# A change to a kernel

A Trainium2 kernel in Tile. Each change is traced through the code before it is run; then its result is given, and at the end why.

## The inputs

From the reference program:

~~~python
D_MODEL = 1024
BATCH = 1
SEQ = 1024
DEPTH = 2
GRID_W = 64
CTX_LEN = 256
N_MIXERS = 2
EPS = 1e-6
RET_HEADS = 4
RET_DK = 256
RET_DV = 512
RET_QK = RET_HEADS * RET_DK
RET_V = RET_HEADS * RET_DV
RET_IN = 2 * RET_QK + 2 * RET_V
RET_CHUNK = 128
ROPE_BASE = 10000.0
LRU_WIDTH = 1280
LRU_BLOCKS = 10
LRU_BW = LRU_WIDTH // LRU_BLOCKS
CONV_W = 4
LRU_C = 8.0
N_RET = (DEPTH + 1) // 2
N_LRU = DEPTH // 2
kernel_name = "hybrid_retention_rglru_prefix_dit"
_drawn_inputs = setup_inputs
def setup_inputs(seed: int = 0) -> dict:
    key = jax.random.key(seed)
    ks = jax.random.split(key, 24)
    f32 = jnp.float32
    nrm = lambda k, shape, s: jax.random.normal(k, shape, f32) * s
    x = nrm(ks[0], (BATCH, SEQ, D_MODEL), 1.0)
    c = nrm(ks[1], (BATCH, D_MODEL), 1.0)
    ctx = nrm(ks[2], (BATCH, CTX_LEN, D_MODEL), 1.0)
    c_ctx = nrm(ks[3], (D_MODEL,), 1.0)
    mod_w = nrm(ks[4], (DEPTH, D_MODEL, 3 * D_MODEL), D_MODEL ** -0.5)
    mod_b = nrm(ks[5], (DEPTH, 3 * D_MODEL), 0.02)
    norm_pre = 1.0 + nrm(ks[6], (DEPTH, D_MODEL), 0.02)
    norm_post = 1.0 + nrm(ks[7], (DEPTH, D_MODEL), 0.02)
    ret_w_in = nrm(ks[8], (N_RET, D_MODEL, RET_IN), D_MODEL ** -0.5)
    base = jnp.log1p(-(2.0 ** (-5.0 - jnp.arange(RET_HEADS, dtype=f32))))
    ret_log_decay = base * (1.0 + nrm(ks[9], (N_RET, 2, RET_HEADS), 0.1))
    ret_gn = 1.0 + nrm(ks[10], (N_RET, RET_V), 0.02)
    ret_w_out = nrm(ks[11], (N_RET, RET_V, D_MODEL), RET_V ** -0.5)
    lru_w_in = nrm(ks[12], (N_LRU, D_MODEL, 2 * LRU_WIDTH), D_MODEL ** -0.5)
    lru_conv_w = nrm(ks[13], (N_LRU, CONV_W, LRU_WIDTH), CONV_W ** -0.5)
    lru_conv_b = nrm(ks[14], (N_LRU, LRU_WIDTH), 0.01)
    lru_w_a = nrm(ks[15], (N_LRU, 2, LRU_BLOCKS, LRU_BW, LRU_BW), LRU_BW ** -0.5)
    lru_b_a = nrm(ks[16], (N_LRU, 2, LRU_WIDTH), 0.01)
    lru_w_x = nrm(ks[17], (N_LRU, 2, LRU_BLOCKS, LRU_BW, LRU_BW), LRU_BW ** -0.5)
    lru_b_x = nrm(ks[18], (N_LRU, 2, LRU_WIDTH), 0.01)
    a_pow_c = jax.random.uniform(ks[19], (N_LRU, 2, LRU_WIDTH), f32, 0.9, 0.999)
    a_base = a_pow_c ** (1.0 / LRU_C)
    lru_lambda = jnp.log(a_base) - jnp.log1p(-a_base)
    lru_w_out = nrm(ks[20], (N_LRU, LRU_WIDTH, D_MODEL), LRU_WIDTH ** -0.5)
    return {"x": x, "c": c, "ctx": ctx, "c_ctx": c_ctx,
            "mod_w": mod_w, "mod_b": mod_b, "norm_pre": norm_pre, "norm_post": norm_post,
            "ret_w_in": ret_w_in, "ret_log_decay": ret_log_decay, "ret_gn": ret_gn, "ret_w_out": ret_w_out,
            "lru_w_in": lru_w_in, "lru_conv_w": lru_conv_w, "lru_conv_b": lru_conv_b,
            "lru_w_a": lru_w_a, "lru_b_a": lru_b_a, "lru_w_x": lru_w_x, "lru_b_x": lru_b_x,
            "lru_lambda": lru_lambda, "lru_w_out": lru_w_out}
def setup_inputs(seed=0):
    import zlib
    import numpy as np
    out = dict(_drawn_inputs(seed))
    spreads = {}
    factors = {'norm_pre': 2.705,
     'norm_post': 4.145,
     'ret_gn': 15.896,
     'lru_conv_b': 5.751,
     'lru_b_a': 64.0,
     'lru_b_x': 46.96}
    for name, (base, spread) in spreads.items():
        noise = np.random.default_rng([zlib.crc32(name.encode()), seed]).standard_normal(out[name].shape)
        drawn = base * np.exp(spread * noise) if base else spread * noise
        out[name] = __import__('jax').numpy.asarray(drawn.astype(out[name].dtype))
    for name, factor in factors.items():
        out[name] = (out[name] * factor).astype(out[name].dtype)
    return out
~~~

## The kernel

This version passes the check below. Parts that the changes do not touch are left out, as marked.

~~~python
from contextlib import ExitStack
import numpy as np
import concourse.bass as bass
import concourse.tile as tile
from concourse import mybir
from concourse._compat import with_exitstack
F = mybir.dt.float32
R = mybir.dt.float32r
BF = mybir.dt.bfloat16
AF = mybir.ActivationFunctionType
ALU = mybir.AluOpType
PSUM = bass.MemoryType.PSUM
DRAM = bass.MemoryType.DRAM
P = 128
D = 1024
KT = D // P
SEQ = 1024
CTX = 256
NTOK = SEQ + CTX
H = 4
DK = 256
DV = 512
# ... lines 23 to 25 left out
GAP = 4
XW = SEQ + GAP + CTX
# ... lines 28 to 48 left out
def hybrid_kernel(ctx: ExitStack, tc: tile.TileContext, x, cx, cst, rope, par, rows, ldec,
                  mod0, modw, wru, wro, wlx, wlg, wgt, wlo, out):
    nc = tc.nc
    V, A, G, T, S = nc.vector, nc.scalar, nc.gpsimd, nc.tensor, nc.sync
# ... lines 53 to 60 left out
    bigp = pool("big")
    def big(shape, dt, name):
        return bigp.tile(shape, dt, tag="big", name=name, bufs=NBIG)
# ... lines 64 to 86 left out
    def rms_rstd(ss):
        V.tensor_scalar(ss, ss, 1.0 / D, EPS, ALU.mult, ALU.add)
        A.activation(ss, ss, AF.Sqrt)
        V.reciprocal(ss, ss)
    GN = (512, 512, 256)
    class Tokens:
# ... lines 93 to 95 left out
        def alloc(self, g, ctx_tile=big):
            for i in range(2):
                if g == 2:
                    self.t[g, i] = ctx_tile([P, KT, C], R, f"{self.name}c{i}")
                else:
                    for a in range(2):
                        self.t[g, a, i] = big([P, 4, 512], R, f"{self.name}{g}{a}{i}")
        def at(self, i, g, k, n=1):
# ... lines 104 to 111 left out
    def w1_load(h, u, raw=None, pair=None):
        if raw is None:
            raw = wp.tile([P, D], F, tag="raw", name="raw", bufs=2)
# ... lines 115 to 121 left out
        raw, wh, wl = (t[:, lo:hi] for t in w)
# ... lines 123 to 137 left out
    cs = epa.tile([P, 2, SEQ], F, name="cs")
# ... lines 139 to 142 left out
    def pbank(name, bufs=6):
# ... lines 144 to 152 left out
    def squares(xts, junk, ss, js):
        for j in js:
            A.activation(junk(), xts[j], AF.Square, accum_out=ss[:, j:j + 1])
    def norm_x(xts, ss):
        rms_rstd(ss[:, 0:len(xts)])
        for j, xt in enumerate(xts):
            if j == 3:
                A.activation(xt, xt, AF.Copy, scale=ss[:, j:j + 1])
            else:
                V.tensor_scalar(xt, xt, ss[:, j:j + 1], None, ALU.mult)
# ... lines 163 to 165 left out
    def modulate(src, dst, g, k, on_y, on_l):
# ... lines 167 to 172 left out
        else:
            V.tensor_scalar(dst, src, gain, shift, ALU.mult, ALU.add)
# ... lines 175 to 191 left out
    def mod_mul(acc, mw):
        for kt in range(KT):
# ... lines 194 to 196 left out
            else:
                V.scalar_tensor_tensor(o, mw[:, kt, :], a, o, ALU.mult, ALU.add)
        V.tensor_tensor(acc[:, 0, :], acc[:, 0, :], acc[:, 1, :], ALU.add)
# ... lines 200 to 203 left out
    V.scalar_tensor_tensor(npg, prm[:, V_SC:V_SC + KT], 1.0, prm[:, V_NP:V_NP + KT], ALU.add, ALU.mult)
# ... lines 205 to 208 left out
    xT = [big([P, 4, 512], F, f"xT{a}") for a in range(2)]
    raws = [big([P, 2, D], F, f"raws{a}") for a in range(2)]
# ... lines 211 to 275 left out
    split_a(4, on=V)
# ... lines 277 to 290 left out
    for k in range(2, KT):
# ... lines 292 to 294 left out
        if k == 5:
            xts = load_x(1, sp_x)
            w6 = w1_load(0, 9, None, big([P, 2, D], R, "un9"))
# ... lines 298 to 320 left out
    start_order.close()
# ... lines 322 to 346 left out
    with ExitStack() as st:
        ep = None
        def mod_vec(layer, kind, vecs):
            accs = [ep.tile([P, D], F, tag=f"acc{w}", name="acc") for w in vecs]
            for k in range(KT):
                mw = ep.tile([P, D], F, tag="mwl", name="mwl", bufs=2)
                S.dma_start(mw, modw[layer, k * P:(k + 1) * P, kind * D:(kind + 1) * D])
                for w, acc in zip(vecs, accs):
                    if k == 0:
                        V.tensor_scalar(acc, mw, act[:, k, w:w + 1], None, ALU.mult)
                    else:
                        V.scalar_tensor_tensor(acc, mw, act[:, k, w:w + 1], acc, ALU.mult, ALU.add)
            return accs
        def mod_sum(layer, kind, vecs, accs):
            for w, acc in zip(vecs, accs):
                if kind == 2:
                    dst = ep.tile([P, D], F, tag="mwl", name="dst", bufs=2)
                    S.dma_start(dst, rows[2 + layer:3 + layer, :].rearrange("o d -> (o d)").partition_broadcast(P))
                    for n in range(2):
                        ps = psa.tile([P, 512], F, tag="md", name="ps_m")
                        T.matmul(ps, ones, acc[:, n * 512:(n + 1) * 512], start=True, stop=True)
                        V.tensor_tensor(dst[:, n * 512:(n + 1) * 512], ps, dst[:, n * 512:(n + 1) * 512], ALU.add)
# ... lines 369 to 371 left out
                else:
                    dst = gm(layer, w, 1 - kind)
                    bias = (V_SC if kind else V_SH) + layer * KT
                    for a in range(2):
# ... lines 376 to 379 left out
                        V.tensor_tensor(dst[:, 4 * a:4 * a + 4], ps.rearrange("p (b c) -> p b c", c=P)[:, :, 0],
                                        prm[:, bias + 4 * a:bias + 4 * a + 4], ALU.add)
                    if kind == 1:
                        V.scalar_tensor_tensor(dst, dst, 1.0, prm[:, V_NP + layer * KT:V_NP + (layer + 1) * KT],
                                               ALU.add, ALU.mult)
        def decays():
# ... lines 386 to 392 left out
            for h in range(H):
# ... lines 394 to 396 left out
                V.scalar_tensor_tensor(m, ct[:, 0], lf, m, ALU.mult, ALU.add)
                A.activation(m, m, AF.Exp)
                G.tensor_tensor(m, m, ct[:, 2], ALU.add)
# ... lines 400 to 404 left out
        def rates():
# ... lines 406 to 410 left out
            V.tensor_scalar(s, e, 2.0, None, ALU.add)
# ... lines 412 to 414 left out
            V.tensor_scalar(r, z, 1.0 / 19, 1.0 / 17, ALU.mult, ALU.add)
            for n in (15, 13, 11, 9, 7, 5, 3, 1):
                V.tensor_tensor(r, r, z, ALU.mult)
                V.tensor_scalar(r, r, 1.0 / n, None, ALU.add)
            V.tensor_tensor(r, r, s, ALU.mult)
            V.tensor_scalar(s, lam, -1.0, 0.0, ALU.mult, ALU.max)
            V.scalar_tensor_tensor(r, r, 2.0, s, ALU.mult, ALU.add)
# ... lines 422 to 433 left out
        def finish_kq(h, g, kq, pse):
# ... lines 435 to 448 left out
            G.tensor_tensor(o2[:, 1], r[1, 0], r[0, 1], ALU.add)
# ... lines 450 to 497 left out
        st0.close()
# ... lines 499 to 534 left out
    epa_st.close()
# ... lines 536 to 538 left out
    ra = pool("retA", p2, side="right")
    def big2(shape, dt, name):
        return b2p.tile(shape, dt, tag="big2", name=name, bufs=2)
    def raw2(name, src):
        raw = ra.tile([P, 2, C], F, tag="raw2", name=name, bufs=3)
        S.dma_start(raw, src)
        return raw
    def raw4(name):
        return ra.tile([P, D], F, tag="raw4", name=name, bufs=2)
    def raw_v(h, c):
        raw = raw4("vraw").rearrange("p (a b) -> p a b", a=2)
        S.dma_start(raw, dv[h][c])
        return raw
    def load_v(h, c, raw=None):
        raw = raw_v(h, c) if raw is None else raw
        vh = ra.tile([P, 2, DV], R, tag="vh", name="vh", bufs=2)
        vl = ra.tile([P, 2, DV], R, tag="vl", name="vl", bufs=2)
# ... lines 556 to 564 left out
    def load_q(h, c, raw=None):
        return split_qk(ra, raw2("qraw", dq[h][c]) if raw is None else raw, "q", 2)
    def load_kd(h, d, c, raw=None):
        if raw is None:
            raw = raw2("ktraw", dkt[h][c])
        kd = (ra if d else rc).tile([P, 2, 2, DK], R, tag="kd", name="kd")
        kh, kl = kd[:, 0], kd[:, 1]
# ... lines 572 to 577 left out
    def state_half(bank, h, d, st_, e, kk, vv):
# ... lines 579 to 586 left out
        else:
            V.scalar_tensor_tensor(st_["t"][:, e, :], st_["t"][:, e, :], cd[:, h, d:d + 1], ps, ALU.mult, ALU.add)
# ... lines 589 to 619 left out
    def back_step(bank, h, i):
        c = BC[i]
        if c:
            qq = bq.pop((h, i))
            for qt in range(2):
                ps = q_state(bank, qq, spB[h], qt)
                o = ra.tile([P, DV], F, tag="opart", name="opart", bufs=8)
# ... lines 627 to 634 left out
    def gate_pieces():
        for u in range(4):
            w = w1_unit(3, 8 + u)
            for g in range(3):
                g_piece(ra, 3, u, g, w, "raw2", 3)
                yield
    rc = None
    class Step:
        pass
    def fwd_load(h, c, raws=(None, None)):
        s = Step()
        s.h, s.c = h, c
        raw = raw2("kraw", dk[h][c]) if raws[0] is None else raws[0]
        if (h, c) == (0, 0):
            kk = ra.tile([P, 2, 2, C], R, tag="kd", name="kT")
        else:
            kk = rc.tile([P, 2, 2, C], R, name="kT")
        A.activation(kk[:, 0], raw, AF.Copy)
        split_l(G, kk[:, 1], raw, kk[:, 0])
        s.kT = kk[:, 0], kk[:, 1]
        s.q = load_q(h, c, raws[1])
        if raws[0] is None:
            s.v = load_v(h, c)
        return s
    back_load(0, 0)
    pieces = gate_pieces()
    for i, n in enumerate((3, 3, 3, 3)):
        if i == 3:
            cur = fwd_load(0, 0)
        for _ in range(n):
            next(pieces)
        back_step(pbank, 0, i)
        back_load(0, i + 1)
    psa_st.close()
    p1.close()
    p2l = ExitStack()
    rd = pool("retD", p2, side="right")
    rc = pool("retC", p2l)
    p2s = ExitStack()
    pa_st = ExitStack()
    psa2 = pool("ps_a", pa_st, PSUM)
    psm = pool("ps_m", p2s, PSUM)
    psy = pool("ps_y", p2s, PSUM)
    def bank_m(name):
        return psm.tile([P, 512], F, tag="m", name=name, bufs=4)
    def bank_a(name):
        return psa2.tile([P, 512], F, tag="a", name=name, bufs=2)
    def bank_y(name):
        return psy.tile([P, 512], F, tag="y", name=name, bufs=2)
    yac, wo = {}, {}
    h2 = Tokens("h2")
    def raw_wo(h, k, raw=None):
        raw = raw4("woraw") if raw is None else raw
        S.dma_start(raw, wro[(4 * h + k) * P:(4 * h + k + 1) * P, :])
        return raw
    def load_wo(h, k, raw=None):
        raw = raw_wo(h, k) if raw is None else raw
        w = big([P, 2, D], R, "wo")
        gn = prm[:, V_GN + 4 * h + k:V_GN + 4 * h + k + 1]
        A.activation(w[:, 0, :], raw, AF.Copy, scale=gn)
        V.scalar_tensor_tensor(w[:, 1, :], raw, gn, w[:, 0, :].bitcast(F), ALU.mult, ALU.subtract)
        wo[h, k] = w
    def out_proj(s, qt, later=False):
        oh, ol = s.og[qt]
        t = 2 * s.c + qt
        pys = [bank_y("py") for _ in range(2)]
        for k in range(4):
            w = wo[s.h, k]
            for i, (o_, w_) in enumerate(((oh, 0), (oh, 1), (ol, 0))):
                for n in range(2):
                    T.matmul(pys[n], o_[:, k, :], w[:, w_, n * 512:(n + 1) * 512],
                             start=k == 0 and i == 0, stop=k == 3 and i == 2)
        def add():
            for n in range(2):
                dst = yac[s.c][:, qt, n * 512:(n + 1) * 512]
                if s.h == 0:
                    A.activation(dst, pys[n], AF.Copy)
                else:
                    V.tensor_tensor(dst, pys[n], dst, ALU.add)
        if later:
            return add
        add()
    gn = [None]
    class Finish:
# ... lines 719 to 725 stand in the diff
            S.dma_start(self.xt, cx[t * P:(t + 1) * P, :] if t < 2 else x[(t - 2) * P:(t - 1) * P, :])
        def load_gate(self):
            t = self.t
            if t in (0, 2):
                gn[0] = rd.tile([P, D], F, tag="gn", name="gn")
                S.dma_start(gn[0], dgn[0 if t else 1].rearrange("o d -> (o d)").partition_broadcast(P))
        def square(self, i):
            junk = rd.tile([P, D], BF, tag="t2", name="junk", bufs=4)
            A.activation(junk, self.y, AF.Square, accum_out=self.ss[:, i:i + 1])
        def root(self, i):
            ss = self.ss[:, i:i + 1]
            V.tensor_scalar(ss, ss, 1.0 / D, EPS, ALU.mult, ALU.add)
            A.activation(ss, ss, AF.Sqrt)
        def gate(self):
            ss = self.ss[:, 0:1]
            V.reciprocal(ss, ss)
            V.scalar_tensor_tensor(self.y, self.y, ss, gn[0], ALU.mult, ALU.mult)
            G.tensor_tensor(self.y, self.y, self.xt, ALU.add)
        def store(self):
            if self.t >= 2:
                G.dma_start(dx1[self.t - 2], self.y)
        def norm(self, xn):
            ss = self.ss[:, 1:2]
            V.reciprocal(ss, ss)
            for lo, o in zip(range(0, D, D // len(xn)), xn):
                A.activation(o, self.y[:, lo:lo + D // len(xn)], AF.Copy, scale=ss)
    def convert(c, xn, ks=range(0, KT, 2), lo_on=(V, G)):
        which = int(c == 0)
        g, lo = (2, 0) if c == 0 else divmod((c - 1) * C, 512)
        if lo == 0 and ks[0] == 0:
            h2.alloc(g, big2)
        for k in ks:
            ps = bank_a("xnT").rearrange("p (a b) -> p a b", a=2)
            y = rd.tile([P, 512], F, tag="t2", name="y", bufs=4).rearrange("p (a b) -> p a b", a=2)
            for a in range(2):
                for j in range(2):
                    m, o = divmod(k + a, KT // len(xn[j]))
                    T.transpose(ps[:, a, j * P:(j + 1) * P], xn[j][m][:, o * P:(o + 1) * P], ident)
            for a in range(2):
                gain, shift = (gm(1, which, i)[:, k + a:k + a + 1] for i in range(2))
                if a:
                    A.activation(y[:, a, :], ps[:, a, :], AF.Identity, bias=shift, scale=gain)
                else:
                    V.tensor_scalar(y[:, a, :], ps[:, a, :], gain, shift, ALU.mult, ALU.add)
            h_ = h2.at(0, g, k, 2)[:, :, lo:lo + C]
            l_ = h2.at(1, g, k, 2)[:, :, lo:lo + C]
            A.activation(h_, y, AF.Copy)
            split_l(lo_on[k // 2 % 2], l_, y, h_)
    def in_v(j):
        return ra.tile([P, D], F, tag=("vh", "vl")[j], name="xnl", bufs=2)
    seq = [(h, c) for h in range(H) for c in range(5)]
    for k in range(4):
        load_wo(0, k)
    prev = None
    mask = None
    def load_mask(h):
        m = rc.tile([P, 2 * C], F, tag="mask", name="mask")
        S.dma_start(m, dmask[h].rearrange("p a b -> p (a b)"))
        return m
    def scores(s, between=None):
        ps = bank_a("sc")
        for kt in range(2):
            n = 0
            for e in range(2):
                for a, b in ((0, 0), (0, 1), (1, 0)):
                    T.matmul(ps[:, kt * C:(kt + 1) * C], s.kT[a][:, e, kt * P:(kt + 1) * P], s.q[b][:, e, :],
                             start=n == 0, stop=n == 5)
                    n += 1
        sf = rd.tile([P, 2 * C], F, tag="t2", name="sf", bufs=4)
        sh = rc.tile([P, 2 * C], R, tag="sch", name="sch")
        sl = rc.tile([P, 2 * C], R, tag="scl", name="scl")
        V.tensor_tensor(sf, ps, mask, ALU.mult)
        A.activation(sh, sf, AF.Copy)
        if between:
            between()
        split_l(V, sl, sf, sh)
        s.sc = (sh, sl)
    def from_state(s):
        for qt in range(2):
            pf = q_state(bank_m, s.q, spF[s.h], qt)
            op = opart[s.h, s.c, qt]
            V.scalar_tensor_tensor(op, pf, qdec(s.h, 0, qt), op, ALU.mult, ALU.add)
# ... lines 808 to 810 left out
    def within(s, qt):
# ... lines 812 to 817 left out
                n += 1
        if s.c:
            op = opart.pop((s.h, s.c, qt))
            V.tensor_tensor(op, o, op, ALU.add)
        else:
            op = rd.tile([P, DV], F, tag="t2", name="o0", bufs=4)
            V.tensor_copy(op, o)
        s.os.append(op)
    def stats(s, qt):
        if qt == 0:
            s.mv = rd.tile([P, 2, 2], F, tag="mv", name="mv", bufs=3)
        bs = rd.tile([P, 6], F, tag="bs", name="bs", bufs=3)
        V.bn_stats(bs, s.os[qt])
        V.bn_aggr(s.mv[:, qt], bs)
    def root(s):
        s.rs = rd.tile([P, 2, 2], F, tag="rs", name="rs", bufs=3)
        V.tensor_scalar(s.rs[:, :, 0], s.mv[:, :, 1], EPS, None, ALU.add)
        A.activation(s.rs[:, :, 0], s.rs[:, :, 0], AF.Sqrt)
    def group_norm(s):
        rs = s.rs
        V.reciprocal(rs[:, :, 0], rs[:, :, 0])
        V.scalar_tensor_tensor(rs[:, :, 1], s.mv[:, :, 0], -1.0, rs[:, :, 0], ALU.mult, ALU.mult)
        for qt in range(2):
            A.activation(s.os[qt], s.os[qt], AF.Identity, bias=rs[:, qt, 1:2], scale=rs[:, qt, 0:1])
    def gated(s):
        s.og, ogs = [], []
        for qt in range(2):
            pt_ = bank_a("ogT").rearrange("p (a b) -> p a b", a=4)
            for k in range(4):
                T.transpose(pt_[:, k, :], s.os[qt][:, k * P:(k + 1) * P], ident)
            og = rd.tile([P, 4, P], F, tag="t2", name="og", bufs=4)
            V.tensor_tensor(og, pt_, s.sg[:, :, qt * P:(qt + 1) * P], ALU.mult)
            oh = rd.tile([P, 4, P], R, tag="oh", name="oh", bufs=2)
            A.activation(oh, og, AF.Copy)
            ogs.append((oh, og))
        for oh, og in ogs:
            ol = rd.tile([P, 4, P], R, tag="ol", name="ol", bufs=2)
            split_l(V, ol, og, oh)
            s.og.append((oh, ol))
    for si, (h, c) in enumerate(seq[:-5]):
        s = cur
        s.os = []
        if c == 0:
            mask = load_mask(h)
        if h == 0:
            yac[c] = big([P, 2, D], F, "yac")
        if c == 0:
            back_load(h + 1, 0)
        scores(s)
        if si == 0:
            back_step(bank_m, 0, 4)
        if c:
            from_state(s)
        if prev is not None:
            out_proj(prev, 0)
        if c < 4:
            kd = load_kd(h, 0, c)
            sF = state_of(stF, h)
        load_sg(s)
        for qt in range(2):
            within(s, qt)
            if c < 4:
                state_half(bank_m, h, 0, sF, qt, kd, s.v)
        for qt in range(2):
            stats(s, qt)
        root(s)
        group_norm(s)
        if c < 4:
            spF[h] = state_split(sF["t"], 0)
        if prev is not None:
            out_proj(prev, 1)
        if c == 0 and h:
            for k in range(4):
                load_wo(h, k)
        back_step(bank_m, h + 1, c)
        if c < 4:
            back_load(h + 1, c + 1)
        cur = fwd_load(*seq[si + 1])
        gated(s)
        prev = s
# ... lines 898 to 903 stand in the diff
    def xn_pair():
        return [[ra.tile([P, D], F, tag="kd", name="xnl")],
                [ra.tile([P, DV], F, tag="opart", name="xnl", bufs=8) for _ in range(2)]]
    def xn_v():
        return [[in_v(j)] for j in range(2)]
    def fin(c, j):
        return fins.get((c, j))
    late = None
    for c in range(5):
        s = cur
# ... lines 914 to 919 stand in the diff
        def piece():
            if pieces:
                pieces.pop(0)()
# ... lines 923 to 945 stand in the diff
        if c < 3:
            ktraw = raw2("ktraw", dkt[h][c + 1])
        if oa:
            oa.square(1)
            oa.root(1)
        if fb:
            fb.gate()
# ... lines 953 to 959 stand in the diff
        if fb:
            fb.square(1)
        add()
        if fb:
            fb.root(1)
        if fa:
            fa.square(0)
        if c < 4:
# ... lines 968 to 974 stand in the diff
        if fa:
            fa.root(0)
        if c < 4:
            state_half(bank_m, h, 0, sF, 0, kd, s.v)
            sp = state_both(0)
            A.activation(sp[0][:, 0], sF["t"][:, 0], AF.Copy)
        piece()
        within(s, 1)
        stats(s, 1)
        root(s)
        if c < 4:
# ... lines 986 to 992 stand in the diff
            fa.store()
        if c < 4:
            split_l(V, sp[1][:, 1], sF["t"][:, 1], sp[0][:, 1])
            spF[h] = sp
# ... lines 997 to 1013 stand in the diff
    wraws = None
    def unit(src, tag, w=D, bufs=3, dst=None, on=G, raw=None):
        dst = dst or wp2
        if raw is None:
            raw = wraws.tile([P, w], F, tag="raw", name="raw", bufs=2)
        S.dma_start(raw, src)
        wh = dst.tile([P, w], R, tag=tag + "h", name="wh", bufs=bufs)
        wl = dst.tile([P, w], R, tag=tag + "l", name="wl", bufs=bufs)
        A.activation(wh, raw, AF.Copy)
# ... lines 1023 to 1033 stand in the diff
        ps = bank_a("pj") if ps is None else ps
        for k in range(KT):
            for i, (w_, x_) in enumerate(((0, 0), (0, 1), (1, 0))):
                T.matmul(ps[:, :GN[g]], w[w_][:, k * P:(k + 1) * P], h2.at(x_, g, k)[:, 0, :],
                         start=k == 0 and i == 0, stop=k == KT - 1 and i == 2)
        return ps
    def project_x(b, g, ps=None):
        if b not in wxs:
            wxs[b] = unit(wlx[b], "wx")
# ... lines 1043 to 1087 stand in the diff
    lp = pool("lru", lst, side="right")
    def wt(nm):
        return lp.tile([P, NTOK], F, tag="wt", name=nm, bufs=10)
    def stage_x(b, done=(), both=None):
        xrp = xrps[b % 2]
        for g in (2, 0, 1):
            if g not in done:
                project_x(b, g)
        xc = wt("xc")
        def cw(j):
            return prm[:, V_CW + 4 * b + j:V_CW + 4 * b + j + 1]
        for o, i, n in ((SEQ, SEQ + GAP, CTX), (0, 0, SEQ)):
            V.tensor_scalar(xc[:, o:o + n], xrp[:, i + 2:i + 2 + n], cw(2), prm[:, V_CB + b:V_CB + b + 1],
                            ALU.mult, ALU.add)
            for j in (0, 1, 3):
                V.scalar_tensor_tensor(xc[:, o:o + n], xrp[:, i + j:i + j + n], cw(j), xc[:, o:o + n],
                                       ALU.mult, ALU.add)
        xh, xl = both or [lp.tile([P, NTOK], R, tag=f"xc{i}", name=f"xc{i}") for i in "hl"]
        def split():
            A.activation(xh, xc, AF.Copy)
            split_l(V, xl, xc, xh)
        if both:
            return xc, (xh, xl), split
        split()
        return xc, (xh, xl)
    def stage_g(b):
        w = unit(wlg[b], "wx") if b else wlg0
        gs = lp.tile([P, SEQ], F, tag="gs", name="gs", bufs=3)
        for g in range(2):
            ps = proj(w, g) if b or g else psg0[:, 0:512]
            o = gs[:, g * 512:(g + 1) * 512]
            A.activation(o, ps, AF.Sigmoid)
            V.tensor_tensor(o, ps, o, ALU.mult)
        return gs
    def gate(b, q, wg, xx, alloc=wt):
        pg = bank_g()
        for g in range(3):
            for i, (w_, x_) in enumerate(((0, 0), (0, 1), (1, 0))):
                T.matmul(pg[:, GO[g]:GO[g] + GN[g]], wg[w_][:, q * P:(q + 1) * P],
                         xx[x_][:, GO[g]:GO[g] + GN[g]], start=i == 0, stop=i == 2)
        d, isx = divmod(q, 2)
        bcol = (V_BX if isx else V_BA) + d * NB + b
        s = alloc(f"gate{q}")
        A.activation(s, pg[:, 0:NTOK], AF.Sigmoid, bias=prm[:, bcol:bcol + 1])
        return s
    def decay(b, gates, allocs=(wt, wt), between=None):
        ats = []
        for d in range(2):
            r = gates[2 * d]
            at = allocs[d]("a")
            col = d * NB + b
            A.activation(at, r, AF.Exp, scale=spc[:, 1, col:col + 1])
            A.activation(r, r, AF.Tanh, scale=spc[:, 0, col:col + 1])
            ats.append(at)
            if d == 0 and between:
                between()
        return ats
    def weigh(d, ats, gates):
        r, qd = gates[2 * d], wt("qd")
        G.tensor_tensor(qd, ats[d], ats[d], ALU.mult)
        V.scalar_tensor_tensor(r, qd, 1.0, r, ALU.add, ALU.mult)
    def stage_r1(b, xc, xx):
        wg = wgs.pop(b)
        gates = [gate(b, q, wg, xx) for q in range(4)]
        ats = decay(b, gates)
        for d in range(2):
            weigh(d, ats, gates)
            G.tensor_tensor(gates[2 * d + 1], gates[2 * d + 1], xc, ALU.mult)
        return ats, gates
    def stage_r2(b, ats, gates, gs, on=G):
        for d in range(2):
            A.activation(gates[2 * d], gates[2 * d], AF.Sqrt)
        hs = []
        for d in range(2):
            at, qd, hh = ats[d], gates[2 * d], gates[2 * d + 1]
            V.tensor_tensor(qd, qd, hh, ALU.mult)
            def dr(a, lo, hi):
                return a[:, lo:hi][:, ::-1] if d else a[:, lo:hi]
            V.tensor_tensor_scan(dr(hh, SEQ, NTOK), dr(at, SEQ, NTOK), dr(qd, SEQ, NTOK), 0.0, ALU.mult, ALU.add)
            last = hh[:, SEQ:SEQ + 1] if d else hh[:, NTOK - 1:NTOK]
            V.tensor_tensor_scan(dr(hh, 0, SEQ), dr(at, 0, SEQ), dr(qd, 0, SEQ), last, ALU.mult, ALU.add)
            hs.append(hh)
        hsum = hs[0][:, 0:SEQ]
        V.tensor_tensor(hsum, hsum, hs[1][:, 0:SEQ], ALU.add)
# ... lines 1172 to 1175 left out
    def load_wg(b, on=G):
        wgs[b] = unit(wgt[b], "wg", 4 * P, 1, lp, on)
# ... lines 1178 to 1189 left out
        return op_.tile([P, D], F, tag="raw", name="raw", bufs=2)
    def load_wl(k, hi=A, lo=V, raw=None):
        w = big([P, 2, D], R, "wl")
        raw = raw_op() if raw is None else raw
# ... lines 1194 to 1212 left out
    def split_g(b, gs):
        both = [op_.tile([P, SEQ], R, tag="og89", name="og89", bufs=4) for _ in range(2)]
# ... lines 1215 to 1218 left out
    def mm4(py, t, k, ns=range(2)):
# ... lines 1220 to 1224 left out
    def finish(t, py, step=D):
        xr = fp.tile([P, D], F, tag="xr", name="xr", bufs=2)
        S.dma_start(xr, dx1[t])
        ss = fp.tile([P, 2], F, tag="ss", name="ss", bufs=2)
        z = fp.tile([P, D], F, tag="z", name="z", bufs=2)
        for n in range(2):
            junk = fp.tile([P, 512], BF, tag="junk", name="junk", bufs=2)
            A.activation(junk, py[n], AF.Square, accum_out=ss[:, n:n + 1])
            V.tensor_tensor(z[:, n * 512:(n + 1) * 512], py[n], gn1[:, n * 512:(n + 1) * 512], ALU.mult)
        V.tensor_tensor(ss[:, 0:1], ss[:, 0:1], ss[:, 1:2], ALU.add)
        rms_rstd(ss[:, 0:1])
        for lo in range(0, D, step):
            hi = lo + step
            V.scalar_tensor_tensor(z[:, lo:hi], z[:, lo:hi], ss[:, 0:1], xr[:, lo:hi], ALU.mult, ALU.add)
            S.dma_start(out[0, t * P:(t + 1) * P, lo:hi], z[:, lo:hi])
    def bank_p():
        py = py4.tile([P, 2, 512], F, tag="py", name="py", bufs=3)
        return [py[:, n, :] for n in range(2)]
    xw9 = [big([P, NTOK + 4 * P], R, "xw9") for _ in range(2)]
# ... lines 1244 to 1251 left out
    raws = [big([P, 2, D], F, "raws") for _ in range(2)]
    wst_b = [load_wl(0, A, V, raws[0][:, 0])]
    raw9 = wraws.tile([P, 4 * P], F, tag="raw", name="raw", bufs=2)
# ... lines 1255 to 1257 left out
    gates8 = [gate(NB - 2, 0, wg, xx)]
    split9()
    gates8.append(gate(NB - 2, 1, wg, xx))
# ... lines 1261 to 1263 left out
    gates8.append(gate(NB - 2, 2, wg, xx))
    wst_b[0]()
    gates8.append(gate(NB - 2, 3, wg, xx))
    G.tensor_tensor(gates8[3], gates8[3], xc8, ALU.mult)
    wst.close()
    op_ = pool("o4", p3)
    def wt_big(nm):
        return big([P, NTOK], F, nm)
# ... lines 1272 to 1277 left out
    gates9 = [gate(NB - 1, 0, wg, xx9)]
    gates9.append(gate(NB - 1, 1, wg, xx9))
# ... lines 1280 to 1283 left out
    gates9.append(gate(NB - 1, 2, wg, xx9, wt_op))
    wst_b[3]()
    gates9.append(gate(NB - 1, 3, wg, xx9, wt_op))
# ... lines 1287 to 1289 left out
    px_st.close()
# ... lines 1291 to 1315 left out
    lst.close()
# ... lines 1317 to 1319 left out
    tail.close()
    fp = pool("fin", p3, side="right")
# ... lines 1322 to 1327 left out
        py = bank_p() if t in (5, 6) else [bank_a("py") for _ in range(2)]
# ... lines 1329 to 1333 left out
    py_st.close()
    pa_st.close()
    p3.close()
def _tables():
# ... lines 1338 to 1356 left out
    row = np.repeat(np.arange(SEQ // grid_w, dtype=np.float32), grid_w)
    col = np.tile(np.arange(grid_w, dtype=np.float32), SEQ // grid_w)
# ... lines 1359 to 1363 left out
def kernel(**inputs):
# ... lines 1365 to 1390 left out
    wa, wx = a["lru_w_a"][0], a["lru_w_x"][0]
    wgt = np.stack([wa[0], wx[0], wa[1], wx[1]], axis=2).reshape(NB, P, 4 * P)
    arrays = {
        "x": a["x"][0], "ctx": a["ctx"][0], "cst": cst, "rope": rope, "par": par, "rows": rows,
        "ldec": a["ret_log_decay"][0].reshape(-1), "mod0": mod0, "modw": a["mod_w"], "wru": wru, "wro": a["ret_w_out"][0],
        "wlx": wl[0], "wlg": wl[1], "wgt": wgt, "wlo": a["lru_w_out"][0],
# ... lines 1397 to 1403 left out
    args.append(nc.dram_tensor("out_0", (1, SEQ, D), F, kind="ExternalOutput").ap())
# ... lines 1405 to 1408 left out
~~~

## The check

Each version is built for the chip and then run in the instruction-level simulator with its race detector on. The run must end, and the outputs must be finite and agree with the reference within bounds. A version can fail by a data race, a semaphore race, a deadlock, NaN or inf, wrong values, a read of memory that it has not written, or a refusal by the build. The simulator fills memory that was never written with NaN and refuses most reads of bytes that still belong to an earlier tile. Tile gives a tile its slot at its first write; tiles of one tag take their slots in the order in which the code first writes them, while other ready work may be reordered; a deadlock over slots is found when the kernel is built.

## Change 1, to the kernel above

~~~diff
--- before.py
+++ after.py
@@ -719,7 +719,7 @@
         def __init__(self, t):
             self.t = t
             self.y = yac[t // 2][:, t % 2, :]
-            self.ss = rd.tile([P, 2], F, tag="ssl", name="ssl", bufs=3)
+            self.ss = rd.tile([P, 2], F, tag="ssl", name="ssl", bufs=6)
         def load(self):
             t = self.t
             self.xt = raw4("xt")
@@ -898,6 +898,7 @@
     last_order = ExitStack()
     last_order.enter_context(tc.manual_schedule())
     h = H - 1
+    wraw = {0: raw_wo(h, 0, ra.tile([P, D], F, tag="kd", name="woraw"))}
     mask = load_mask(h)
     fins = {}
     xnl = {}
@@ -914,6 +915,7 @@
         s.os = []
         fa = None
         oa, fb = fin(c - 2, 0), fin(c - 2, 1)
+        na, nb = fin(c - 3, 0), fin(c - 3, 1)
         if c:
             fa = fins[c - 1, 0] = Finish(2 * c - 2)
         pieces = [lambda k=k: convert(c - 3, xnl[c - 3], (k,), (G, G)) for k in range(0, KT, 2)] if c > 2 else []
@@ -923,23 +925,25 @@
         scores(s, late)
         load_sg(s)
         if c == 1:
-            for k in (1, 2):
+            for k in (1, 2, 3):
                 load_wo(h, k, wraw[k])
         if fa:
             fa.load()
         if c == 0:
             ktraw = raw2("ktraw", dkt[h][0])
-            wraw = {0: raw_wo(h, 0), 3: raw_wo(h, 3, ra.tile([P, D], F, tag="kd", name="woraw"))}
+            wraw[1] = raw_wo(h, 1)
         if c < 4:
             raws = [raw2("raw", d[h][c + 1]) for d in (dk, dq)]
         if fb:
             fb.square(0)
+        if na:
+            xnl[c - 3] = xn_pair()
+            na.norm(xnl[c - 3][0])
+            nb.norm(xnl[c - 3][1])
         if c:
             from_state(s)
         if fb:
             fb.root(0)
-        if c == 1:
-            load_wo(h, 3, wraw[3])
         if c < 4:
             kd = load_kd(h, 0, c, ktraw)
             sF = state_of(stF, h)
@@ -953,7 +957,6 @@
             fb.store()
         if fa:
             fa.load_gate()
-        piece()
         add = out_proj(prev, 0, True)
         if c < 4:
             vraw = raw_v(h, c + 1)
@@ -968,7 +971,7 @@
             cur = fwd_load(h, c + 1, raws)
         if c == 0:
             load_wo(h, 0, wraw[0])
-            wraw[1] = raw_wo(h, 1)
+            wraw[3] = raw_wo(h, 3, ra.tile([P, D], F, tag="kd", name="woraw"))
         piece()
         within(s, 0)
         stats(s, 0)
@@ -986,7 +989,6 @@
             split_l(V, sp[1][:, 0], sF["t"][:, 0], sp[0][:, 0])
             state_half(bank_m, h, 0, sF, 1, kd, s.v)
             A.activation(sp[0][:, 1], sF["t"][:, 1], AF.Copy)
-        piece()
         group_norm(s)
         if fa:
             fa.gate()
@@ -997,17 +999,14 @@
             cur.v = load_v(h, c + 1, vraw)
         if c == 0:
             wraw[2] = raw_wo(h, 2)
-        if oa:
-            xnl[c - 2] = (xn_pair, xn_pair, xn_v)[c - 2]()
-            oa.norm(xnl[c - 2][0])
-            fb.norm(xnl[c - 2][1])
+        piece()
         late = out_proj(prev, 1, True)
         if fa:
             fb = fins[c - 1, 1] = Finish(2 * c - 1)
             fb.load()
+        piece()
         gated(s)
         prev = s
-    last_order.close()
     p2l.close()
     wst = ExitStack()
     wp2 = pool("w3", wst)
@@ -1023,11 +1022,6 @@
         split_l(on, wl, raw, wh)
         return wh, wl
     wxs = {}
-    xrps = [big([P, XW + 3], F, f"xrp{i}") for i in range(2)]
-    for t_ in xrps:
-        V.memset(t_[:, 0:2], 0.0)
-        V.memset(t_[:, 2 + SEQ:2 + SEQ + GAP], 0.0)
-        V.memset(t_[:, XW + 2:XW + 3], 0.0)
     GO = (0, 512, SEQ)
     XO = (2, 2 + 512, 2 + SEQ + GAP)
     def proj(w, g, ps=None):
@@ -1043,45 +1037,68 @@
         ps = proj(wxs[b], g, ps)
         A.activation(xrps[b % 2][:, XO[g]:XO[g] + GN[g]], ps[:, :GN[g]], AF.Copy)
     fins[4, 0], fins[4, 1] = Finish(8), Finish(9)
+    (c0, c1), (d0, d1), (e0, e1) = ((fins[c, 0], fins[c, 1]) for c in (2, 3, 4))
+    late()
+    d1.square(0)
+    d1.root(0)
+    xnl[2] = xn_v()
+    c0.norm(xnl[2][0])
+    c1.norm(xnl[2][1])
+    d0.square(1)
+    d0.root(1)
     wxs[0] = unit(wlx[0], "wx", on=V, raw=ra.tile([P, D], F, tag="kd", name="wraw"))
+    add = out_proj(prev, 0, True)
+    d1.gate()
+    d1.store()
+    convert(2, xnl[2], (0, 2))
     wxs[1] = unit(wlx[1], "wx", raw=raw4("wraw"))
+    e0.load()
+    add()
+    e0.square(0)
+    e0.root(0)
+    add = out_proj(prev, 1, True)
+    convert(2, xnl[2], (4, 6))
+    d1.square(1)
+    d1.root(1)
     xnl[3] = xn_v()
-    late()
-    fins[3, 1].square(0)
-    fins[3, 1].root(0)
-    fins[3, 0].square(1)
-    fins[3, 0].root(1)
-    fins[3, 0].norm(xnl[3][0])
-    fins[3, 1].gate()
-    fins[3, 1].store()
-    out_proj(prev, 0)
-    fins[3, 1].square(1)
-    fins[3, 1].root(1)
-    fins[3, 1].norm(xnl[3][1])
-    convert(2, xnl[2])
-    out_proj(prev, 1)
+    d0.norm(xnl[3][0])
+    d1.norm(xnl[3][1])
+    e1.load()
+    e0.gate()
+    e0.store()
+    add()
+    e1.square(0)
+    e1.root(0)
     p2s.close()
     px_st = ExitStack()
     px = pool("ps_g", px_st, PSUM)
-    xnl[4] = xn_v()
-    for j in range(2):
-        f = fins[4, j]
-        f.load()
-        f.square(0)
-        f.root(0)
-        f.gate()
-        f.store()
-        f.square(1)
-        f.root(1)
-        f.norm(xnl[4][j])
-    wlg0 = unit(wlg[0], "wx", raw=raw4("graw"))
     def bank_g():
         return px.tile([P, 1536], F, tag="gt", name="gt", bufs=2)
-    for b in range(2):
-        for g in (2, 0):
-            project_x(b, g, bank_g())
-        convert(3 + b, xnl[3 + b])
+    xrps = [big([P, XW + 3], F, f"xrp{i}") for i in range(2)]
+    for t_ in xrps:
+        V.memset(t_[:, 0:2], 0.0)
+        V.memset(t_[:, 2 + SEQ:2 + SEQ + GAP], 0.0)
+        V.memset(t_[:, XW + 2:XW + 3], 0.0)
+    project_x(0, 2, bank_g())
+    e1.gate()
+    e1.store()
+    e0.square(1)
+    e0.root(1)
+    xnl[4] = xn_v()
+    e0.norm(xnl[4][0])
+    wlg0 = unit(wlg[0], "wx", raw=raw4("graw"))
+    convert(3, xnl[3], (0, 2))
+    project_x(0, 0, bank_g())
+    e1.square(1)
+    e1.root(1)
+    e1.norm(xnl[4][1])
+    convert(3, xnl[3], (4, 6))
+    project_x(1, 2, bank_g())
+    convert(4, xnl[4], (0, 2))
+    project_x(1, 0, bank_g())
+    convert(4, xnl[4], (4, 6))
     psg0 = proj(wlg0, 0, bank_g())
+    last_order.close()
     p2.close()
     wraws = pool("w3raw", wst)
     lst = ExitStack()
~~~

### Trace

1. The hunks in order.
 - `ssl` in `rd`: 3 to 6 slots.
 - `wraw[0]` moves ahead of the loop, into tag `kd` of `ra`.
 - New names `na, nb` for `fin(c - 3, ..)`.
 - At c=1, `load_wo` covers 1, 2, 3 at once; at c=0 `wraw[1]` takes `raw4`.
 - `xn_pair` and both norms move from the end of trip c-2+2 to the middle of the next trip.
 - Two `piece()` calls move; `wraw[3]` takes `kd` after `load_wo(h, 0, ..)`.
 - `last_order.close()` moves to just before `p2.close()`.
 - `xrps` (tag `big`) moves after `px` opens.
 - The tail is rewritten: norms, converts in halves, output projections with deferred adds, `bank_g` projections.

2. `ssl` and its size. A tile is `[P, 2]` fp32, 8 bytes; three more slots cost under 100 bytes per partition even with 32-byte padding. The pool total cannot be formed from the printed lines. Lifetimes: `fins[c-1,0]` is first written by `fa.square(0)` in trip c and last read by `na.norm` in trip c+2. Trip 3: live before the norms are fins[0,0], [0,1], [1,0], and `fb.square(0)` adds [1,1], making 4. The norms drop it to 2, then fa makes 3. Trip 4 is alike. Tail: fins[2,0], [2,1], [3,0], then d1 makes 4; c0 and c1 finish, then e0 and e1 make 4. Six slots cover this; three would not have.

3. Could tag `kd` deadlock if `ra` holds one slot of it? The order in code is `wraw[0]`, `wraw[3]`, xn(0), xn(1), `wraw` for wlx[0]. `wraw[0]` is last read by `load_wo(h, 0, wraw[0])`, printed directly before the `wraw[3]` DMA. `wraw[3]` is last read by `load_wo(h, 3)` at c=1, before the pair of trip 3. xn(0) is last read by the transposes of `convert(0)`, which are the pieces of trip 3; the pair of trip 4 follows. Every needed reader is issued earlier, provided all pieces run.

4. Do all four pieces run? `piece()` remains after the `wraw[3]` lines and after the `sp[0][:, 0]` copy; it is added before `late = out_proj(..)` and before `gated(s)`. All four are unconditional, and `range(0, KT, 2)` gives four entries. The lambda's late-bound c is still right inside the trip, and `xnl[c - 3]` is set before the first call. Nothing is left over.

5. Are the norm inputs ready? In trip 2, `oa` = fins[0,0] runs `square(1)`, `root(1)`, and `fb` = fins[0,1] runs gate, `square(1)`, `root(1)`. Trip 3 then norms both. fins[0,1] exists from the end of trip 1. For the tail, c0 and c1 = fins[2,*] get their second root in trip 4. Each `norm` takes one reciprocal on column 1 and each `gate` one on column 0, so none is inverted twice.

6. Tag `opart`, 8 slots. In trip 3 before `within`, (3,3,*) and (3,4,*) are live, 4 tiles; trip 2's were last read by `gated`. The pair adds 2, total 6. In trip 4 there are 2 plus 2, once `convert(0)` has let go. It fits.

7. Tag `raw4`, 2 slots. Trip 0: `wraw[1]`, then vraw; `load_v` frees vraw before `wraw[2]`. Trip 1: `load_wo` of 1 and 2 frees both before `fa.load()`. Trip 2: xt of t=1 and xt of t=2 fill both; `fb.gate()` frees one before `raw_v`. Tail: d1's xt is live and `wraw` for wlx[1] comes after `d1.gate()`; `e0.load()` and `e1.load()` follow, the latter reusing the wlx raw already split. `graw` comes after `e0.gate()` and `e1.gate()`. No request precedes its release.

8. Tags `vh`/`vl`, 2 slots each. xn(2), xn(3), xn(4) need xn(2) gone before `e0.norm`. `convert(2, .., (0, 2))` and `(4, 6)` both stand before `xnl[3]`, so xn(4) takes that slot. v of (3,4) is read only in trip 4's `within`, already issued.

9. Tag `big`. Counted in code order, the old version has yac[3], yac[4], four `wo`, four h2 tiles of g=0 and two `xrps`, 12 beside whatever else lives. Counted in the same way, the new order has in trip 4 yac[2..4] + 4 wo + 4 h2 = 11; at `convert(3, .., (0, 2))` h2 4 + xrps 2 + yac[4] + 2 new g=1 tiles = 9, `wo` being done. At c=1, `load_wo` of 1 to 3 comes after trip 0's `late` matmuls, the last readers of wo[2,*]. No worse than the old peak.

10. Does anything read `h2` before it is written? `project_x(0, 2, ..)` reads g=2, that is `convert(0)` of trip 3. `project_x(0, 0, ..)` reads g=0, converts 1 and 2, both earlier. `psg0` also reads g=0. Allocation of g=1 needs `lo == 0 and ks[0] == 0`: c=3 with (0, 2) gives divmod(512, 512) = (1, 0), and it runs before (4, 6). c=4 has lo=256, so it does not allocate again. `xrps` is bound and its edges are zeroed before the first `project_x`, which writes the interiors.

11. PSUM. Deferred adds use two `y` banks: `late()` runs before the next `out_proj`, the first `add()` before the second, the last before `p2s.close()`. `m` 4 + `y` 2 = 6 banks give way to `gt` 2 x 3 = 6, with `a` at 2: eight, as the Trainium skill's PSUM page gives. Each `bank_g` tile of `project_x` is drained by its activation before the third request. The accumulation groups remain whole.

12. Do fixed orders form a cycle across engines? A `project_x` whose `bank_g` tile lies on the old `y` banks waits for the last `add()` on VectorE, which waits only for earlier matmuls. `e0.norm` on ScalarE waits for `convert(2)` transposes, earlier on TensorE. The GpSimd gate adds wait on loads issued earlier. These edges point back in code order. Data values: `late()` fills yac[3][:, 1] before `d1.square(0)`; `add()` precedes `e0.square(0)` and `e1.square(0)`; `e0.gate` keeps the gn of t=2, and gates precede stores.

13. Closing `p2l` within the manual order frees `rc`; its keys, mask and score tiles were read in trip 4, while `og` lives in `rd`. How the builder treats pools opened under the manual order is not printed here.

14. No fault is found. The riskiest access is the `kd` slot shared by `wraw[0]`, `wraw[3]` and the norm pairs, closed by `load_wo(h, 0, wraw[0])` and the four `piece()` calls. What remains open is the unseen space total and builder behaviour. The forecast is that it passes.

Verdict before the run: it passes the check (chance of passing: 83 in 100).

### Result

The version passed the check.

## Why change 1 passed

A near version deadlocked:

~~~text
DeadlockException: Deadlock detected!
Tile ssl_9695 (needed by I-9751, InstActivation from kernel.py::734) is waiting for a slot of tag 'ssl' (without tag= or offset=, a tile's tag is its name) of pool 'retD' (bufs=3); all of that tag's slots are held by ssl_9285, ssl_9474, ssl_9499.
Tile vraw_9817 (needed by I-9818, InstDMACopy from kernel.py::550) is waiting for a slot of tag 'raw4' of pool 'retA' (bufs=2); all of that tag's slots are held by xt_9696, xt_9744.
If the tiles on a line above must be live at the same time, raise bufs= for their tag or give some of them another tag.
  line 1421, in kernel: with tile.TileContext(nc) as tc:
~~~

From that version to this one:

~~~diff
--- before.py
+++ after.py
@@ -720,5 +720,5 @@
             self.t = t
             self.y = yac[t // 2][:, t % 2, :]
-            self.ss = rd.tile([P, 2], F, tag="ssl", name="ssl", bufs=3)
+            self.ss = rd.tile([P, 2], F, tag="ssl", name="ssl", bufs=6)
         def load(self):
             t = self.t
@@ -1000,4 +1000,5 @@
         if c == 0:
             wraw[2] = raw_wo(h, 2)
+        piece()
         late = out_proj(prev, 1, True)
         if fa:
@@ -1022,9 +1023,4 @@
         return wh, wl
     wxs = {}
-    xrps = [big([P, XW + 3], F, f"xrp{i}") for i in range(2)]
-    for t_ in xrps:
-        V.memset(t_[:, 0:2], 0.0)
-        V.memset(t_[:, 2 + SEQ:2 + SEQ + GAP], 0.0)
-        V.memset(t_[:, XW + 2:XW + 3], 0.0)
     GO = (0, 512, SEQ)
     XO = (2, 2 + 512, 2 + SEQ + GAP)
@@ -1079,4 +1075,9 @@
     def bank_g():
         return px.tile([P, 1536], F, tag="gt", name="gt", bufs=2)
+    xrps = [big([P, XW + 3], F, f"xrp{i}") for i in range(2)]
+    for t_ in xrps:
+        V.memset(t_[:, 0:2], 0.0)
+        V.memset(t_[:, 2 + SEQ:2 + SEQ + GAP], 0.0)
+        V.memset(t_[:, XW + 2:XW + 3], 0.0)
     project_x(0, 2, bank_g())
     e1.gate()
~~~

The place most likely to break was tag `ssl`, because the change lets the statistics of a token tile live longer. `fins[c-1, 0]` first writes its tile in `fa.square(0)` of trip c, and its last reader is now `na.norm` in the middle of trip c+2. In trip 3, fins[0,0], [0,1] and [1,0] are live when `fb.square(0)` writes the tile of [1,1]: four tiles. `self.ss = rd.tile([P, 2], F, tag="ssl", name="ssl", bufs=6)` holds them.

The near version had `bufs=3`. Its message says an `InstActivation` waits for a slot of `ssl` in pool `retD` while three others hold all of them. That agrees with the fourth write above; which trip it was is likely trip 3, since the message names tiles and not the trip. The `raw4` line, where `vraw_9817` waits on two `xt` tiles, likely follows from it: `xt` is freed by `fb.gate()`, which needs the root of the blocked square.

The near version also lacked the `piece()` before `late = out_proj(prev, 1, True)`, leaving three calls per trip for four pieces, and it placed `xrps` earlier. The message names neither, so their effect alone is not run. The rule, that a tile waits until an earlier one of its tag is released when all of that tag's slots are held, comes from the message and the check's text.

On a chip. No chip run of this version is shown, and a pass in the simulator leaves that open.

The trace in hindsight. Step 2 decided it: four live `ssl` tiles, where "three would not have" sufficed, which the near version's message bears out. Step 4 closed the other risk, four calls for four pieces. Clumsy but not false, step 1: "end of trip c-2+2" is the end of trip c; the diff moves the norms from there, for `xnl[0]` and `xnl[1]`, to the middle of the next trip. False, step 2: in the tail "e0 and e1 make 4" does not hold, because `d0.norm` and `d1.norm` stand before `e1.square(0)`; `e0.square(0)` makes three live `ssl` tiles and `e1.square(0)` finds only that of e0, so two. The peak of four, in trips 3 and 4 and at `d1.square(0)`, stands. Step 9 rested on left-out lines: how many `big` slots exist (`NBIG`) and what else lives there are not printed, so "No worse than the old peak" holds only for the tiles that the step counts. Step 13 left the builder's handling of pools opened under the manual order unseen. The result settles for this build that the space fits, that `big` does not deadlock and that the longer manual order builds.

To carry over. When a change moves a tile's last reader into a later trip of a loop, count the tiles of its tag live at the next first write and compare with `bufs`, here four `ssl` tiles against three or six.
